# A change to a kernel

A Trainium2 kernel in raw Bass. Each change is traced through the code before it is run; then its result is given, and at the end why.

## The inputs

From the reference program:

~~~python
D_MODEL = 2048
BATCH = 1
SEQ = 256
DEPTH = 1
DEC_BATCH = 8
DEC_SEQ = 8
PAST_LEN = 2048
PAGE_SIZE = 128
MIX_WIDTH = D_MODEL
POOL_WIDTH = MIX_WIDTH // 2
POOL_WINDOWS = (2, 4, 8, 16)
POOL_GROUP = POOL_WIDTH // len(POOL_WINDOWS)
POOL_BUF = max(POOL_WINDOWS) - 1
RWKV_WIDTH = MIX_WIDTH - POOL_WIDTH
HEAD_DIM = 64
N_HEADS = RWKV_WIDTH // HEAD_DIM
DECAY_LORA = 64
AAA_LORA = 64
GATE_LORA = 160
SHIFT_WIDTH = 3 * RWKV_WIDTH + DECAY_LORA + AAA_LORA + GATE_LORA
PROJ_WIDTH = POOL_WIDTH + SHIFT_WIDTH
LNX_EPS = 64e-5
RMS_EPS = 1e-6
N_EXPERTS = 16
N_EXPERT_GROUPS = 4
EXPERTS_PER_GROUP = N_EXPERTS // N_EXPERT_GROUPS
TOP_K = 2
GROUP_SCORE_K = 2
D_EXPERT = D_MODEL // 2
MOE_BLOCK = 128
kernel_name = "hybrid_pool_rwkv7_moe_adaln_step"
~~~

The reference program's inputs, by name, type and shape:

~~~text
x_prompt: float32 [1, 256, 2048]
x_sample: float32 [8, 8, 2048]
state_wkv: float32 [1, 8, 16, 64, 64]
state_pool: float32 [1, 8, 15, 1024]
state_shift: float32 [1, 8, 3360]
c_prompt: float32 [1, 2048]
c_sample: float32 [8, 2048]
w_ada: float32 [1, 2048, 12288]
b_ada: float32 [1, 12288]
norm1_g: float32 [1, 2048]
norm2_g: float32 [1, 2048]
w_in: float32 [1, 2048, 4384]
w_pool: float32 [1, 4, 256, 256]
pool_scale: float32 [1, 1024]
mu_shift: float32 [1, 3360]
w0: float32 [1, 1024]
w2: float32 [1, 64, 1024]
a0: float32 [1, 1024]
a2: float32 [1, 64, 1024]
g2: float32 [1, 160, 1024]
k_k: float32 [1, 1024]
k_a: float32 [1, 1024]
r_k: float32 [1, 1024]
lnx_w: float32 [1, 1024]
lnx_b: float32 [1, 1024]
w_out: float32 [1, 2048, 2048]
w_router: float32 [2048, 16]
b_router: float32 [16]
w_gate: float32 [1, 16, 2048, 1024]
w_up: float32 [1, 16, 2048, 1024]
w_down: float32 [1, 16, 1024, 2048]
final_g: float32 [2048]
~~~

## The kernel

This version passes the check below. Parts that the changes do not touch are left out, as marked.

~~~python
from contextlib import ExitStack
import concourse.bass as bass
from concourse import mybir
from concourse.alu_op_type import AluOpType as ALU
ACT = mybir.ActivationFunctionType
AX = mybir.AxisListType
F32 = mybir.dt.float32
I32 = mybir.dt.int32
U32 = mybir.dt.uint32
P = 128
D = 2048
KT = D // P
# ... lines 13 to 24 left out
C = 64
# ... lines 26 to 30 left out
NE, NG, EPG = 16, 4, 4
FE = 1024
FT = FE // P
UNIT = 4096
SLOT = 64
MAXB = NE + (2 * T - 1) // SLOT
# ... lines 37 to 43 left out
def at(first, n=1):
    return slice(first, first + n) if isinstance(first, int) else bass.ds(first, n)
def earlier(eng, sem, turns, each=1):
    if not isinstance(turns, int) or turns > 0:
        eng.wait_ge(sem, turns * each)
class Order:
    def __init__(self, eng, sem, base=0):
        self.eng, self.sem, self.base, self.n = eng, sem, base, 0
    def did(self, ins):
        self.n += 1
        ins.then_inc(self.sem, 1)
        return ins
    def settle(self):
        self.eng.wait_ge(self.sem, self.base + self.n)
# ... lines 58 to 70 left out
def build(nc, A, O):
    ctx = ExitStack()
    with ctx:
        def sb(name, shape, dt=F32, scope=None):
            return (scope or ctx).enter_context(nc.sbuf_tensor(name, shape, dt))
        own = {}
        def sem(name, scope=None):
            handle = (scope or ctx).enter_context(nc.semaphore(name))
            own.setdefault(id(scope), []).append(handle)
            return handle
        PS = ctx.enter_context(nc.psum_tensor("PS", [P, 8, 512], F32))
# ... lines 82 to 110 left out
        ld_w = [sem(f"ld_w{j}") for j in range(4)]
        ld_wide = [sem(f"ld_wide{j}") for j in range(3)]
        s_wo = [sem(f"s_wo{j}") for j in range(4)]
        w_out = A["w_out"][0].rearrange("(k p) n -> p k n", p=P)
        wx = ring[:, 0:2 * P * KT].rearrange("p (j k n) -> p j k n", j=2, k=KT)
        s_wx = [sem(f"s_wx{j}") for j in range(2)]
        x_early = ring[:, 2 * P * KT:2 * P * KT + 3 * T].rearrange("p (k t) -> p k t", k=3)
        s_xe = sem("s_xe")
        zrow = silT[:, :, :].rearrange("p k n -> p (k n)")[:, 0:27 * NC9].rearrange("p (j c) -> p j c", j=27)
        shift_out = sem("shift_out")
        past_pe, past_ve, past_pool = (sem(n) for n in "past_pe past_ve past_pool".split())
        phase_a(nc, A, O, sb, sem, prep, locals())
# ... lines 123 to 125 left out
        phase_b(nc, A, O, sb, sem, heads, locals())
        clear(nc, own[id(heads)])
        heads.close()
        phase_mix(nc, A, O, sb, sem, locals())
def phase_a(nc, A, O, sb, sem, sc, G):
    PS, ident, eps, PT, bT, adaT, silT = (G[k] for k in "PS ident eps PT bT adaT silT".split())
# ... lines 132 to 135 left out
    with ExitStack() as es:
# ... lines 137 to 148 left out
        t_raw, raw_ev, raw_out = (sem(n, sc) for n in "t_raw raw_ev raw_out".split())
        ld_x = [sem(f"ld_x{i}", sc) for i in range(3)]
        ld_c, ld_s, ld_p, ld_b, ld_pool = (sem(n, sc) for n in "ld_c ld_s ld_p ld_b ld_pool".split())
        ld_a = [sem(f"ld_a{j}", sc) for j in range(3)]
        hlo_ok, w1_done = (sem(n, sc) for n in "hlo_ok w1_done".split())
        id_ready, prow_zero, cs_ready = (sem(n, sc) for n in "id_ready prow_zero cs_ready".split())
        t_par, t_c, t_s, t_pool, t_x, x_evac, ada_mm, ada_used = (
            sem(n, sc) for n in "t_par t_c t_s t_pool t_x x_evac ada_mm ada_used".split())
        ada_copied, ada_red, par_ev, c_ev, sq_done, sqrt_done, xs_done, gp_seq, ve_seq, sil_a, x_evac2 = (
            sem(n, sc) for n in "ada_copied ada_red par_ev c_ev sq_done sqrt_done xs_done gp_seq ve_seq sil_a x_evac2".split())
        block = es.enter_context(nc.Block())
        @block.sync
        def _(sp):
            sp.dma_start(crow[0:1, :], A["c_prompt"]).then_inc(ld_c, 16)
            sp.dma_start(crow[1:NC9, :], A["c_sample"]).then_inc(ld_c, 16)
            def unit(n):
                c0 = GROUPS[n // 4] * P
                if n >= 3:
                    sp.wait_ge(ada_used, n - 2)
                sp.dma_start(part[n % 3], w_ada4[n % 4, :, :, c0:c0 + 1024]).then_inc(ld_a[n % 3], 16)
# ... lines 169 to 189 left out
        def _(act):
# ... lines 191 to 205 left out
            for i, (t0, n) in enumerate(TILES):
                nc.scalar.activation(ss2[0:n, i:i + 1], ss[0:n, i:i + 1], ACT.Sqrt, bias=eps[0:n, 0:1],
                                     scale=1.0 / D).then_inc(sqrt_done, 1)
            for k in range(0, KT, 2):
                act.wait_ge(t_x, k + 1)
                nc.scalar.copy(hT[:, k, :], PS[:, 4 + k % 4, 0:T]).then_inc(x_evac, 1)
# ... lines 212 to 230 left out
        def _(pe):
# ... lines 232 to 246 left out
            def unit(n):
                if n % 4 == 0 and n:
                    pe.wait_ge(ada_copied, n // 4)
                pe.wait_ge(ld_a[n % 3], 16 * (n // 3) + 16)
                for k in range(4):
                    kt = 4 * (n % 4) + k
                    for c in range(2):
                        g = 2 * c + k % 2
                        m = nc.tensor.matmul(PS[32 * g:32 * g + 32, 0, :], silT[:, kt, :],
                                             part[n % 3][:, k, 512 * c:512 * c + 512], start=(kt < 2),
                                             stop=(kt >= KT - 2), skip_group_check=True)
                m.then_inc(ada_used, 1)
# ... lines 259 to 399 left out
def modulate(nc, ve, o, hT, gs, sh, here=None, done=None, ks=range(0, KT, 4)):
# ... lines 401 to 422 left out
def phase_b(nc, A, O, sb, sem, sc, G):
    PS, ident, eps, PT, bT, adaT, silT, catT = (G[k] for k in "PS ident eps PT bT adaT silT catT".split())
# ... lines 425 to 430 left out
    with ExitStack() as es:
        t = lambda name, shape, dt=F32: sb(name, shape, dt, scope=sc)
        s = lambda names: [sem(n, None if n in ("ld_lora", "ld_sraw", "out_w", "out_p", "out_l", "out_m") else sc)
# ... lines 434 to 476 left out
        ld_a2 = [ld_a2, sem("ld_a3", sc)]
# ... lines 478 to 497 left out
        def states_out(eng, i, landed, rows=(0, 1)):
# ... lines 499 to 512 left out
        def masks(ve, o):
            ve.wait_ge(k_iota, 6)
            tt, ts = nc.vector.tensor_tensor, nc.vector.tensor_scalar
# ... lines 516 to 673 left out
        def _(pe):
# ... lines 675 to 683 left out
            def mixed(j, k, i, whole):
# ... lines 685 to 689 left out
                for r in (slice(0, P),) if whole else half:
                    nc.tensor.matmul(PS[r, j, 0:T], G["wo"][:, j, k, r], catT[:, k, :], start=(k == 0), stop=False,
                                     skip_group_check=True)
# ... lines 693 to 758 left out
            def pair(i, last):
# ... lines 760 to 767 left out
                def summed(bank, ones_, right):
                    for r in half:
                        m = nc.tensor.matmul(W[bank][r, 0:T], ones_[:, r], right[:, :], start=True, stop=True,
                                             skip_group_check=True)
# ... lines 772 to 814 left out
                def each(bank, left, right, start, stop, chunks=NCH):
                    for c in range(chunks):
                        for h, r in enumerate(half):
                            m = nc.tensor.matmul(W[bank][r, c * C:(c + 1) * C], left(c, h), right(c, h),
                                                 start=(start and c == 0), stop=(stop and c == chunks - 1),
                                                 skip_group_check=True)
# ... lines 821 to 849 left out
                for h, r in enumerate(half):
                    m = nc.tensor.matmul(W[2][r, 4 * C:5 * C], sgy[:, 1, :], ident[:, r], start=False, stop=False,
                                         skip_group_check=True)
                m.then_inc(t_g, 1)
                for h, r in enumerate(half):
                    nc.tensor.matmul(W[3][r, 4 * C:5 * C], ident[:, r], sgy[:, 0, :], start=True, stop=False,
                                     skip_group_check=True)
                ada(i, 1, 1)
                pe.wait_ge(bd_ok, 6 * i + 6)
                for c in range(4):
# ... lines 860 to 882 left out
                    for h, r in enumerate(half):
                        m = nc.tensor.matmul(W[1][r, 0:C], bkt[:, c, r], uv[:, c, r], start=True, stop=True,
                                             skip_group_check=True)
# ... lines 886 to 922 left out
            for k in range(KT - 1):
                nc.tensor.matmul(PS[:, 3, 0:T], G["wo"][:, 3, k, :], catT[:, k, :], start=(k == 0), stop=False,
                                 skip_group_check=True)
# ... lines 926 to 928 left out
        def _(act):
            act.wait_ge(k_zero, 1)
            for q in range(8):
# ... lines 932 to 943 left out
                nc.scalar.copy(plast[:, q % 2, :], bank[:, T - P:T]).then_inc(pool_in, 1)
                act.wait_ge(pool_in, q + 1)
                act.sem_inc(pre_ev, 1)
                if q == 5:
                    act.wait_ge(t_pt, 4)
                    nc.scalar.copy(ptok[:, :], PS[:, 3, :]).then_inc(ptok_ev, 1)
# ... lines 950 to 954 left out
            nc.scalar.copy(ptok[:, :], PS[:, 3, :]).then_inc(ptok_ev, 1)
# ... lines 956 to 961 left out
            def pair(i, last):
# ... lines 963 to 983 left out
                nc.scalar.copy(gg[:, :], W[3][:, 0:T]).then_inc(lev, 1)
# ... lines 985 to 1001 left out
                nc.scalar.copy(asum[:, :], PS[:, 3, :]).then_inc(a_cp, 1)
                act.wait_ge(t_tok, i + 1)
                nc.scalar.copy(bkt[:, :, :].rearrange("p c j -> p (c j)"), span(2, 5 * P)).then_inc(tok_ev, 1)
# ... lines 1005 to 1010 left out
                nc.scalar.copy(sgy[:, :, :].rearrange("p x t -> p (x t)"), W[3][:, 0:P]).then_inc(sg_ev, 1)
                for c in range(4):
                    now = slice(0, 5, 4) if c == 0 else slice(c, c + 1)
                    act.wait_ge(t_g, 4 * i + c + 1)
                    nc.scalar.copy(gs_[:, now, :], cut(W[2][:, 0:T])[:, now, :]).then_inc(g_ev, 1)
                    act.wait_ge(t_u, 4 * i + c + 1)
                    nc.scalar.copy(uv[half[1], now, half[1]], cut(W[0][:, 0:T])[half[1], now, :]).then_inc(u_ev2, 1)
                    if c == 1:
                        act.wait_ge(a_half, 4 * i + 4)
                        act.wait_ge(a_turn, 2 * i + 1)
                        nc.scalar.copy(asum[:, :], PS[:, 3, :]).then_inc(a_cp, 1)
                act.wait_ge(t_y, i + 1)
                nc.scalar.copy(yw[:, :], W[3][:, 0:T]).then_inc(yt_ev, 1)
# ... lines 1024 to 1029 left out
                nc.scalar.copy(pout[:, :], W[2][0:C, 0:P]).then_inc(so_ev, 1)
                nc.scalar.copy(sout[:, :, :].rearrange("p b j -> p (b j)"), W[1]).then_inc(so_ev, 1)
# ... lines 1032 to 1041 left out
        def _(ve):
# ... lines 1043 to 1086 left out
            def first(i, o):
# ... lines 1088 to 1090 left out
            first(0, o)
            o.settle()
            base = o.n
            def pair(i, last):
# ... lines 1095 to 1174 left out
                for n in range(1, LEVELS + 1):
# ... lines 1176 to 1186 left out
                    elif n == 3:
# ... lines 1188 to 1191 left out
                        if not last:
                            first(i + 1, o)
                nc.vector.scalar_tensor_tensor(out=rk[:, :], in0=zr[:, :], scalar=pc[:, K_RK:K_RK + 1], in1=k2[:, :],
                                               op0=ALU.mult, op1=ALU.mult).then_inc(rk_ok, 1)
                for c in range(4):
# ... lines 1197 to 1200 left out
                    end = lam[:, C * c + C - 1:C * c + C]
                    if c == 0:
                        nc.vector.tensor_scalar(st[:, :], W[1][:, 0:C], end, None, ALU.mult).then_inc(st_ok, 1)
                    else:
                        nc.vector.scalar_tensor_tensor(out=st[:, :], in0=W[1][:, 0:C], scalar=end, in1=stl[:, :],
# ... lines 1206 to 1248 left out
            with ve.Fori(1, PAIRS - 1) as i:
                pair(i, False)
            pair(PAIRS - 1, True)
def phase_mix(nc, A, O, sb, sem, G):
    PS, ident, eps, PT, adaT, catT, ring, wo, w_out, s_wo, past_pe, past_pool, ld_w = (
        G[k] for k in "PS ident eps PT adaT catT ring wo w_out s_wo past_pe past_pool ld_w".split())
    x2 = sb("x2", [P, 3, D])
    h2 = sb("h2", [P, 3, D])
# ... lines 1257 to 1259 left out
    nine = slice(C, C + NC9)
    gtr = x2[nine, 2, :]
    xt_dram, gate_dram, x_early, s_xe = (G[k] for k in "xt_dram gate_dram x_early s_xe".split())
    chosen, scores, sel, wts, dest = (sb(n, [P, 3, NE]) for n in "chosen scores sel wts dest".split())
# ... lines 1264 to 1270 stand in the diff
    token9 = sb("token9", [P, 3, NC9])
    ss4 = sb("ss4", [P, 3, 4])
    ssq = sb("ssq", [P, 8])
    cat = catT[:, :, :].rearrange("p k t -> p (k t)")
    gtm = cat[:, 0:2 * D].rearrange("p (v n) -> p v n", v=2)
    (s_x, s_br, s_rt, o_own, p_own, u_wo, gated, x2t_ok, ht_ok, t_back, xr_ev, sq_t, acc_ok, t_ss, ss_ok,
     sd_ok, t_rt, rt_ev, t_sb, sb_ev, t_sr, sr_ev, t_lg, lg_ok, sc_ok, t_hb, hb_ev, ch_ok, t_pos, k_own, a_own,
     s_fg, s_fin, y_out, t_gt, s_ev, gt_ev, rz, t_sh, sh_ev, t_pb, pb_ev, g_out, s_gt, be_ok) = (
        sem("m_" + n) for n in ("s_x s_br s_rt o_own p_own u_wo gated x2t_ok ht_ok t_back xr_ev sq_t acc_ok t_ss "
                                "ss_ok sd_ok t_rt rt_ev t_sb sb_ev t_sr sr_ev t_lg lg_ok sc_ok t_hb hb_ev ch_ok t_pos "
                                "k_own a_own s_fg s_fin y_out t_gt s_ev gt_ev rz t_sh sh_ev t_pb pb_ev g_out s_gt be_ok").split())
    (pick_ok, t_pk, xs_ev, t_xt, xt_ev, act_ev, up_ev, t_at, at_ev, dn_ev, pw_ok, t_pw, pw_ev, t_sc, sc_ev,
     x_ok, p2, w_own, sq_ok, f_own, fin_own, yg_ok, xd_ok, xs0_ev, xt0_ev) = (
# ... lines 1284 to 1289 stand in the diff
    w_down = A["w_down"][0].rearrange("e (q p k) n -> e q p (k n)", q=4, p=P)
    def load_unit(eng, e, u):
        src = (w_gate, w_up)[u % 2][at(e), u // 2] if u < 8 else w_down[at(e), u - 8]
        eng.dma_start(ring[:, (u % 6) * UNIT:(u % 6 + 1) * UNIT], src.rearrange("e p n -> p (e n)")).then_inc(ld_e[u % 6], 16)
    shrow = ring[0:NC9, 3 * UNIT:3 * UNIT + 27 * P]
    def unit(u, n):
        return ring[:, (u % 6) * UNIT:(u % 6 + 1) * UNIT].rearrange("p (k n) -> p k n", n=n)
    def gather(pe, b, rows9=None):
        pe.wait_ge(pick_ok, b + 1)
        for i, (t0, n) in enumerate(TILES):
            m = nc.tensor.matmul(PS[nine, 7, 0:SLOT], token9[0:n, i, :], pick[0:n, i, :], start=(i == 0), stop=(i == 2))
        m.then_inc(t_pb, 1)
        for i in range(3):
            if i == 2:
                pe.wait_ge(pb_ev, b + 1)
                if rows9 is not None:
                    pe.wait_ge(rows9, 4)
            for c in range(4):
                m = nc.tensor.matmul(PS[C * (c % 2):C * (c % 2) + C, 4 + c // 2, :], pick[:, i, :], hrow[:, c, i, :],
                                     start=(i == 0), stop=(i == 2), skip_group_check=True)
        m.then_inc(t_pk, 1)
    def picked_shift(ve, b):
        ve.wait_ge(t_pb, b + 1)
        nc.vector.tensor_copy(pick[nine, 2, :], PS[nine, 7, 0:SLOT]).then_inc(pb_ev, 1)
    def picks(ve, b):
        earlier(ve, t_pk, b)
        for i in range(3):
            ts_ = nc.vector.tensor_scalar(pick2[:, i, :], slotf[:, :], d01[:, 0, i:i + 1], None, ALU.is_equal)
        ts_.then_inc(p2, 1)
        ve.wait_ge(p2, 2 * b + 1)
        for i, (t0, n) in enumerate(TILES):
            m = nc.vector.scalar_tensor_tensor(out=pick[0:n, i, :], in0=slotf[0:n, :], scalar=d01[0:n, 1, i:i + 1],
                                               in1=pick2[0:n, i, :], op0=ALU.is_equal, op1=ALU.add)
        m.then_inc(pick_ok, 1)
        ve.wait_ge(pick_ok, b + 1)
        nc.vector.tensor_scalar(slotf[:, :], slotf[:, :], float(SLOT), None, ALU.add).then_inc(p2, 1)
        ve.wait_ge(p2, 2 * b + 2)
# ... lines 1327 to 1335 left out
    sum4 = mt("sum4", [P, NE])
    pairT = cat[:, 2 * D:2 * D + KT * (32 + NC9)].rearrange("p (k c) -> p k c", k=KT)
    sb4, srt = mt("sb4", [P, NE]), mt("srt", [P, 3, NE])
# ... lines 1339 to 1344 left out
    lower, first, steps = mt("lower", [P, EPG, EPG]), mt("first", [P, NG]), mt("steps", [P, T // SLOT])
    count = mt("count", [P, NE])
    flat = over[:, :, :, :].rearrange("p a e j -> p (a e j)")
    full = flat[:, 0:NE * (T // SLOT)].rearrange("p (e k) -> p e k", e=NE)
    near, far = (flat[:, n:n + 3 * NE].rearrange("p (i e) -> p i e", i=3) for n in (96, 144))
    small = mt("small", [P, 16, 3])
    nb = mt("nb", [P, 4, NE])
    browt = mt("browt", [P, NE])
    be = sqb[0:1, :, :].rearrange("p j t -> p (j t)")[:, 0:32 * NE].rearrange("p (b e) -> p b e", b=32)
# ... lines 1354 to 1359 left out
    logit = mt("logit", [P, 3, NE])
# ... lines 1361 to 1363 left out
    def mix_sync(sp):
        sp.dma_start(mg[:, 3:KT, :], xt_dram[:, 3 * T:KT * T].rearrange("p (k t) -> p k t", t=T)).then_inc(s_x, 16)
        sp.wait_ge(rz, 1)
        sp.dma_start(wrt[:, :, 0:NE], A["w_router"].rearrange("(k p) e -> p k e", p=P)).then_inc(s_rt, 16)
        sp.dma_start(browt[:, :], A["b_router"].partition_broadcast(P)).then_inc(s_br, 16)
        for n in range(6, KT):
# ... lines 1370 to 1378 left out
            elif n in (10, 11, 13):
                if n == 11:
                    sp.wait_ge(u_wo, 6)
                elif n == 13:
# ... lines 1383 to 1387 left out
    def mix_gpsimd(pool):
# ... lines 1389 to 1398 left out
        own(nc.gpsimd.memset(hflat[:, 960 + KT * T:3 * D], 0.0))
# ... lines 1400 to 1425 left out
        for g in range(NG):
            own(nc.gpsimd.memset(first[:, g:g + 1], float(NG - g)))
# ... lines 1428 to 1438 left out
    def mix_tensor(pe):
        def product(g, j):
# ... lines 1441 to 1450 left out
            if n < 4:
                for h in range(2):
                    r = slice(64 * h, 64 * h + 64)
                    m = nc.tensor.matmul(PS[r, j, 0:T], w[:, KT - 1, r], catT[:, KT - 1, :], start=False,
                                         stop=True, skip_group_check=True)
# ... lines 1456 to 1461 left out
        def router(g, tiles=range(4)):
            pe.wait_ge(ht_ok, 4 * g + tiles[-1] + 1)
            for j in tiles:
                m = nc.tensor.matmul(PS[32 * j:32 * j + 32, 7, 0:T], wrt[:, 4 * g + j, :], hT[:, 4 * g + j, :],
                                     start=(g == 0), stop=(4 * g + j >= KT - 5), skip_group_check=True)
            if g == 3:
                m.then_inc(t_rt, 1)
        def shifts(first, last):
            for j in range(first, last):
# ... lines 1471 to 1557 left out
        nc.tensor.matmul(PS[:, 1, 112:160], ones[:, :], picked, start=True, stop=True, skip_group_check=True
# ... lines 1559 to 1568 left out
        gather(pe, 0, s_ev)
    def mix_scalar(act):
        nc.scalar.activation(ssq[:, 3:4], eps[:, 0:1], ACT.Sqrt)
        for h, (first, last) in enumerate(((0, 16), (16, 27))):
            act.wait_ge(t_sh, h + 1)
            nc.scalar.copy(shrow[:, first * P:last * P], PS[0:NC9, 4:8, :].rearrange("p c n -> p (c n)")
                           [:, 0:(last - first) * P]).then_inc(sh_ev, 1)
# ... lines 1576 to 1582 left out
        def rows(g):
            act.wait_ge(t_back, g + 1)
            for i, (t0, n) in enumerate(TILES):
                nc.scalar.copy(x2[0:n, i, 512 * g:512 * g + 512], PS[0:n, 4 + i, :]).then_inc(xr_ev, 1)
# ... lines 1587 to 1589 left out
        nc.scalar.copy(sb4[:, :], PS[:, 7, 320:336]).then_inc(sb_ev, 1)
        act.wait_ge(t_sr, 1)
        nc.scalar.copy(srt[:, :, :].rearrange("p i e -> p (i e)"), PS[:, 7, 336:384]).then_inc(sr_ev, 1)
# ... lines 1593 to 1600 left out
        nc.scalar.copy(rlg[0:96, 0:T], PS[0:96, 7, 0:T])
        nc.scalar.copy(rlg[96:P, 0:T], PS[96:P, 7, 0:T]).then_inc(rt_ev, 1)
        square(15)
        act.wait_ge(t_ss, 1)
        nc.scalar.activation(ssq[:, 4:7], PS[:, 4:7, 0:1].rearrange("p i o -> p (i o)"), ACT.Sqrt, bias=eps[:, 0:1], scale=1.0 / D
                             ).then_inc(ss_ok, 1)
        nc.scalar.activation(ssq[:, 7:8], eps[:, 0:1], ACT.Sigmoid)
        act.wait_ge(lg_ok, 1)
        nc.scalar.activation(scores[:, :, :], logit[:, :, :], ACT.Sigmoid).then_inc(sc_ok, 1)
        for q, (is_h, i, c) in enumerate(ROWS):
            n = TILES[i][1]
            act.wait_ge(t_hb, 3 * (q // 3) + 3)
            if is_h:
                m = nc.scalar.activation(hrow[0:n, c, i, :], PS[0:n, HB[q % 6], :], ACT.Copy, scale=ssq[0:n, 4 + i:5 + i])
            else:
                m = nc.scalar.copy(x2[0:n, i, 512 * c:512 * c + 512], PS[0:n, HB[q % 6], :])
            m.then_inc(hb_ev, 1)
        for c in range(4):
            act.wait_ge(t_gt, c + 1)
            nc.scalar.copy(hrow[nine, c, 2, :], PS[0:NC9, SB[c], :]).then_inc(s_ev, 1)
        for c in range(4):
            nc.scalar.copy(gtr[:, 512 * c:512 * c + 512], PS[32:32 + NC9, SB[c], :]).then_inc(gt_ev, 1)
    def mix_vector(ve):
        o = Order(ve, o_own)
        tt, ts = nc.vector.tensor_tensor, nc.vector.tensor_scalar
# ... lines 1626 to 1628 left out
        step(ts(gs2[:, :, :], adaT[:, SC_M:SC_M + KT, :], 1.0, None, ALU.add))
        step(tt(gs2[:, :, :], gs2[:, :, :], PT[:, R_G2:R_G2 + KT].unsqueeze(2).broadcast_to([P, KT, NC9]), ALU.mult))
        o.did(nc.vector.tensor_reduce(sum4[:, :], ident[:, :].rearrange("p (g e) -> p e g", g=4)[:, 0:NE, :], AX.X,
# ... lines 1632 to 1635 left out
        for n in range(KT):
# ... lines 1637 to 1649 left out
            o.did(ts(hT[:, n, 0:NP_TOK], out[:, 0:NP_TOK], gs2[:, n, 0:1], None, ALU.mult))
# ... lines 1651 to 1653 left out
        step(nc.vector.reciprocal(ssq[:, 4:7], ssq[:, 4:7]))
        ve.wait_ge(t_lg, 1)
        ve.wait_ge(sr_ev, 1)
        step(tt(logit[:, :, :], PS[:, 0:3, 0:NE],
                ssq[:, 4:7].unsqueeze(2).broadcast_to([P, 3, NE]), ALU.mult))
# ... lines 1659 to 1662 left out
        step(tt(sel[:, :, :], scores[:, :, :], browt[:, :].unsqueeze(1).broadcast_to([P, 3, NE]), ALU.add))
# ... lines 1664 to 1690 left out
        step(tt(eq, eq, first[:, :].unsqueeze(1).broadcast_to([P, 3, NG]), ALU.mult))
# ... lines 1692 to 1702 left out
        step(ts(small[:, 2, :], small[:, 2, :], 1e-37, None, ALU.max))
        step(nc.vector.reciprocal(small[:, 2, :], small[:, 2, :]))
        step(tt(wts[:, :, :], wts[:, :, :], small[:, 2, :].unsqueeze(2).broadcast_to([P, 3, NE]), ALU.mult))
        ve.wait_ge(t_pos, 1)
        step(nc.vector.tensor_reduce(count[:, :], PS[:, 1, 112:160].rearrange("p (i e) -> p e i", i=3), AX.X, ALU.add))
        step(tt(full[:, :, :], count[:, :].unsqueeze(2).broadcast_to([P, NE, T // SLOT]),
                steps[:, :].unsqueeze(1).broadcast_to([P, NE, T // SLOT]), ALU.is_gt))
# ... lines 1710 to 1712 left out
        step(ts(nb[:, 2, :], nb[:, 2, :], float(SLOT), None, ALU.mult))
        step(tt(dest[:, :, :], PS[:, 1, 64:112].rearrange("p (i e) -> p i e", e=NE),
                nb[:, 2, :].unsqueeze(1).broadcast_to([P, 3, NE]), ALU.add))
        big = 8192.0
        o.did(nc.vector.scalar_tensor_tensor(out=near[:, :, :], in0=dest[:, :, :], scalar=-big, in1=chosen[:, :, :],
                                             op0=ALU.add, op1=ALU.mult))
        o.did(nc.vector.scalar_tensor_tensor(out=far[:, :, :], in0=dest[:, :, :], scalar=1.0, in1=chosen[:, :, :],
                                             op0=ALU.add, op1=ALU.mult))
# ... lines 1721 to 1724 left out
        o.did(ts(d01[:, 0, :], d01[:, 0, :], big, None, ALU.add))
        o.did(ts(d01[:, 1, :], d01[:, 1, :], -1.0, None, ALU.add))
        o.settle()
        picks(ve, 0)
        picked_shift(ve, 0)
        o.did(tt(be[:, :, :], nb[0:1, 1, :].unsqueeze(1).broadcast_to([1, 32, NE]),
                 bnum[:, :].unsqueeze(2).broadcast_to([1, 32, NE]), ALU.is_le))
        o.did(tt(odd[:, :], bnum[:, 0:32:2], nb[0:1, 1, NE - 1:NE].broadcast_to([1, 16]), ALU.is_lt))
        for v, k in ((near, 0), (far, 1)):
            o.did(tt(v[:, :, :], dest[:, :, :], d01[:, k, :].unsqueeze(2).broadcast_to([P, 3, NE]), ALU.is_equal))
        o.settle()
        o.did(nc.vector.tensor_reduce(bef[:, :], be[:, :, :], AX.X, ALU.add))
        o.did(nc.vector.tensor_reduce(npair[:, 1:2], odd[:, :], AX.X, ALU.add))
        for v in (near, far):
# ... lines 1739 to 1750 stand in the diff
    with ExitStack() as es:
        t = lambda name, shape: sb(name, shape, scope=es)
        xs = t("xs", [P, 2, 512])
        xt = t("xt", [P, KT, SLOT])
        sgt = t("sgt", [P, FE // 2])
        att = t("att", [P, FT // 2, 2, SLOT])
        pw = t("pw", [P, 2, 3, SLOT])
        pwt = t("pwt", [P, T])
        ysb = t("ysb", [P, 4, 512])
        tmp = t("tmp", [P, 2, 512])
        fg = h2[:, 0, :]
# ... lines 1762 to 1767 stand in the diff
        last = [(i, *TILES[i], c) for i in (2, 0, 1) for c in range(4)]
        LB = (2, 3, 0, 1, 6, 7)
        ysg = ring[:, 0:D].rearrange("p (c n) -> p c n", c=4)
        @block.sync
        def _(sp):
            mix_sync(sp)
            for u in range(6, 12):
                sp.wait_ge(used[u % 6], 1)
                load_unit(sp, 0, u)
            sp.wait_ge(be_ok, 1)
            n = blocks(sp)
            with sp.Fori(1, n) as b:
                e = sp.value_load(bei[0:1, bass.ds(b, 1)], min_val=0, max_val=NE - 1)
# ... lines 1781 to 1789 stand in the diff
            for h in range(2):
                sp.wait_ge(s_fin, 3 + h)
                sp.dma_start(O["y_prompt"][0, P:2 * P, h * D // 2:(h + 1) * D // 2],
                             x2[:, 1, h * D // 2:(h + 1) * D // 2]).then_inc(y_out, 16)
            sp.wait_ge(y_out, 64)
        @block.tensor
        def _(pe):
            mix_tensor(pe)
            def gather_turn(b):
                pe.wait_ge(xs_ev, b + 1)
                for q in range(2):
                    for m_ in range(4):
                        m = nc.tensor.transpose(PS[:, 6 + q, m_ * P:(m_ + 1) * P], xs[:, q, m_:512:4], ident[:, :])
                m.then_inc(t_xt, 1)
            def send_back(j, r):
                i, t0, n_, c = back[r]
                if r == 0:
                    pe.wait_ge(dn_ev, j * 2)
                    pe.wait_ge(pw_ev, j * 2)
# ... lines 1809 to 1815 stand in the diff
                    for c in range(2):
                        u = 2 * q + c
                        pe.wait_ge(ld_e[u % 6], 32 * b + 16 * (u // 6) + 16)
                        for k in range(4):
                            for g in range(2):
                                m = nc.tensor.matmul(PS[C * g:C * g + C, c, :], xt[:, 4 * q + k, :],
                                                     unit(u, FE)[:, k, 512 * g:512 * g + 512],
                                                     start=(q == 0 and k == 0), stop=(q == 3 and k == 3),
                                                     skip_group_check=True)
                            if k == 3:
                                m.then_inc(used[u % 6], 1)
                            step = 4 * q + 2 * c + k // 2
                            if k % 2 and 1 <= step <= NBK and h == 0 and not isinstance(j, int):
# ... lines 1829 to 1842 stand in the diff
                for i in range(3):
                    m = nc.tensor.matmul(PS[side[h], 2, i * P:(i + 1) * P], pw[:, 0, i, :], ident[:, :],
# ... lines 1845 to 1861 stand in the diff
            gather_turn(0)
            pe.wait_ge(xt0_ev, 1)
            experts(0, 0)
# ... lines 1865 to 1879 stand in the diff
                    pe.wait_ge(xd_ok, r - 9)
                nc.tensor.matmul(PS[0:n_, LB[r % 6], :], pwt[:, t0:t0 + n_], (ysb if i == 2 else ysg)[:, c, :], start=True,
                                 stop=True).then_inc(t_sc, 1)
        @block.scalar
        def _(act):
            mix_scalar(act)
            def gather_out(b):
# ... lines 1887 to 1903 stand in the diff
                m.then_inc(dn_ev, 1)
            act.wait_ge(t_pk, 1)
            nc.scalar.copy(xs[:, 0, :], PS[:, 4, :]).then_inc(xs_ev, 1)
            act.wait_ge(t_xt, 1)
            nc.scalar.copy(xt[:, 8:16, :].rearrange("p (h m) s -> p m h s", h=2),
                           PS[:, 7, :].rearrange("p (m h s) -> p m h s", m=4, h=2)).then_inc(xt0_ev, 1)
            experts(0, 0)
# ... lines 1911 to 1919 stand in the diff
                    act.wait_ge(x_ok, n * NBK + r + 3)
                else:
                    act.wait_ge(xd_ok, r - 3)
                nc.scalar.activation(h2[0:n_, 1, 512 * c:512 * c + 512], x2[0:n_, i, 512 * c:512 * c + 512], ACT.Square,
                                     accum_out=ss4[0:n_, i, c:c + 1]).then_inc(sq_ok, 1)
                if c == 3:
                    act.wait_ge(f_own, r // 4 + 1)
                    nc.scalar.activation(ssq[0:n_, 4 + i:5 + i], ssq[0:n_, i:i + 1], ACT.Sqrt, bias=eps[0:n_, 0:1],
                                         scale=1.0 / D).then_inc(a_own, 1)
        @block.vector
        def _(ve):
            mix_vector(ve)
            def turned(b):
                ve.wait_ge(t_xt, b + 1)
                for q in range(2):
                    m = nc.vector.tensor_copy(xt[:, 8 * q:8 * q + 8, :].rearrange("p (h m) s -> p m h s", h=2),
                                              PS[:, 6 + q, :].rearrange("p (m h s) -> p m h s", m=4, h=2))
                m.then_inc(xt_ev, 1)
            def gated_rows(b, r):
                i, t0, n_, c = back[r]
                ve.wait_ge(t_sc, NBK * b + r + 1)
# ... lines 1941 to 1959 stand in the diff
            ve.wait_ge(t_xt, 1)
            nc.vector.tensor_copy(xt[:, 0:8, :].rearrange("p (h m) s -> p m h s", h=2),
                                  PS[:, 6, :].rearrange("p (m h s) -> p m h s", m=4, h=2)).then_inc(xt_ev, 1)
            experts(0, 0)
# ... lines 1964 to 1972 stand in the diff
                ve.wait_ge(sq_ok, 4 * at_ + 4)
                o.did(nc.vector.tensor_reduce(ssq[0:n_, i:i + 1], ss4[0:n_, i, :], AX.X, ALU.add))
            def inverse(at_, i):
                n_ = TILES[i][1]
                ve.wait_ge(a_own, at_ + 1)
                nc.vector.reciprocal(ssq[0:n_, 4 + i:5 + i], ssq[0:n_, 4 + i:5 + i]).then_inc(fin_own, 1)
                ve.wait_ge(fin_own, at_ + 1)
            def finish(i, lo, hi):
                n_ = TILES[i][1]
                xx = x2[0:n_, i, lo:hi]
                nc.vector.scalar_tensor_tensor(out=xx, in0=xx, scalar=ssq[0:n_, 4 + i:5 + i], in1=fg[0:n_, lo:hi],
                                               op0=ALU.mult, op1=ALU.mult).then_inc(s_fin, 1)
# ... lines 1985 to 1995 stand in the diff
                    nc.vector.tensor_tensor(tmp[0:n_, r % 2, :], PS[0:n_, LB[r % 6], :], gtm[0:n_, 1, 512 * c:512 * c + 512],
                                            ALU.mult).then_inc(sc_ev, 1)
                else:
                    xx = x2[0:n_, i, 512 * c:512 * c + 512]
                    nc.vector.tensor_tensor(xx, xx, PS[0:n_, LB[r % 6], :], ALU.add).then_inc(xd_ok, 1)
                if r == 8:
                    squares(0, 2)
# ... lines 2003 to 2009 stand in the diff
            squares(2, 1)
            inverse(2, 1)
            for h in range(2):
                finish(1, h * D // 2, (h + 1) * D // 2)
        @block.gpsimd
        def _(pool):
# ... lines 2016 to 2040 left out
            def add(b, r):
                i, t0, n_, c = back[r]
                pool.wait_ge(sc_ev, NBK * b + r + 3)
                xx = x2[0:n_, i, 512 * c:512 * c + 512]
                nc.gpsimd.tensor_tensor(xx, xx, tmp[0:n_, r % 2, :], ALU.add).then_inc(x_ok, 1)
            weights(0)
            weights(1)
            with pool.Fori(1, n) as j:
                for r in range(NBK):
                    add(j, r)
                weights(j * 2)
                weights(j * 2 + 1)
            for r in range(4):
                c = last[r][3]
# ... lines 2055 to 2060 stand in the diff
OUTPUTS = [("y_prompt", (1, NP_TOK, D)), ("y_sample", (NB, NL, D)), ("wkv_p", (1, 1, RW // HD, HD, HD)),
           ("pool_p", (1, 1, BUF, PW)), ("shift_p", (1, 1, SH)), ("wkv_s", (1, NB, RW // HD, HD, HD)),
           ("pool_s", (1, NB, BUF, PW)), ("shift_s", (1, NB, SH))]
def kernel(**inputs):
# ... lines 2065 to 2074 left out
~~~

## The check

Each version is built for the chip and then run in the instruction-level simulator with its race detector on. The run must end, and the outputs must be finite and agree with the reference within bounds. A version can fail by a data race, a semaphore race, a deadlock, NaN or inf, wrong values, a read of memory that it has not written, or a refusal by the build. The simulator fills memory that was never written with NaN and refuses most reads of bytes that still belong to an earlier tile.

## Change 1, to the kernel above

~~~diff
--- before.py
+++ after.py
@@ -1264,7 +1264,7 @@
     d01 = sb("d01", [P, 2, 3])
     w01 = sb("w01", [P, 2, 3])
     bei = sb("bei", [1, 64], I32)
-    odd, npair = sb("odd", [1, 16]), sb("npair", [1, 2])
+    odd, npair = sb("odd", [1, 16]), sb("npair", [1, 3])
     slotf, slotw = sb("slotf", [P, SLOT]), sb("slotw", [P, SLOT])
     pick = sb("pick", [P, 3, SLOT])
     pick2 = sb("pick2", [P, 3, SLOT])
@@ -1284,6 +1284,7 @@
         sem("e_" + n) for n in ("pick_ok t_pk xs_ev t_xt xt_ev act_ev up_ev t_at at_ev dn_ev pw_ok t_pw pw_ev "
                                 "t_sc sc_ev x_ok p2 w_own sq_ok f_own fin_own yg_ok xd_ok xs0_ev xt0_ev").split())
     ld_e = [sem(f"ld_e{j}") for j in range(6)]
+    dn_half, yl_ev, p_fin = (sem("e_" + n) for n in "dn_half yl_ev p_fin".split())
     used = [sem(f"used{j}") for j in range(6)]
     w_gate = A["w_gate"][0].rearrange("e (q p k) n -> e q p (k n)", q=4, p=P)
     w_up = A["w_up"][0].rearrange("e (q p k) n -> e q p (k n)", q=4, p=P)
@@ -1739,12 +1740,13 @@
             o.did(tt(v[:, :, :], v[:, :, :], wts[:, :, :], ALU.mult))
         o.settle()
         o.did(ts(npair[:, 0:1], npair[:, 1:2], 2.0, None, ALU.mult))
+        o.did(ts(npair[:, 2:3], npair[:, 1:2], -1.0, None, ALU.add))
         o.did(ts(bef[:, :], bef[:, :], float(NE - 1), None, ALU.min))
         for v, k in ((near, 0), (far, 1)):
             o.did(nc.vector.tensor_reduce(w01[:, k, :], v[:, :, :], AX.X, ALU.add))
         o.settle()
         o.did(nc.vector.tensor_copy(bei[:, 0:32], bef[:, :]))
-        o.did(nc.vector.tensor_copy(bei[:, 32:34], npair[:, :]))
+        o.did(nc.vector.tensor_copy(bei[:, 32:35], npair[:, :]))
         o.settle()
         ve.sem_inc(be_ok, 1)
     mixing.close()
@@ -1762,6 +1764,7 @@
         block = es.enter_context(nc.Block())
         blocks = lambda eng: eng.value_load(bei[0:1, 32:33], min_val=NE, max_val=MAXB + 1)
         pairs = lambda eng: eng.value_load(bei[0:1, 33:34], min_val=NE // 2, max_val=(MAXB + 1) // 2)
+        before_last = lambda eng: eng.value_load(bei[0:1, 34:35], min_val=NE // 2 - 1, max_val=(MAXB + 1) // 2 - 1)
         side = [slice(C * h, C * h + C) for h in range(2)]
         back = [(i, t0, n, c) for i, (t0, n) in enumerate(TILES) for c in range(4)]
         NBK = len(back)
@@ -1781,9 +1784,10 @@
                 for u in range(12):
                     sp.wait_ge(used[u % 6], 2 * b + u // 6)
                     load_unit(sp, e, u)
-            sp.wait_ge(t_pk, n + 1)
+            sp.wait_ge(t_pk, n)
             sp.dma_start(fg, A["final_g"].partition_broadcast(P)).then_inc(s_fg, 16)
             sp.wait_ge(s_fin, 1)
+            sp.wait_ge(p_fin, 2)
             sp.dma_start(O["y_sample"].rearrange("b l d -> (b l) d"), x2[0:C, 2, :]).then_inc(y_out, 16)
             sp.wait_ge(s_fin, 2)
             sp.dma_start(O["y_prompt"][0, 0:P], x2[:, 0, :]).then_inc(y_out, 16)
@@ -1809,7 +1813,7 @@
                 pe.wait_ge(sc_ev, NBK * j + r + 1)
                 nc.tensor.matmul(PS[0:n_, 2 + r % 2, :], pwt[:, t0:t0 + n_], ysb[:, c, :], start=True,
                                  stop=True).then_inc(t_sc, 1)
-            def experts(j, h):
+            def experts(j, h, end=False):
                 b = j * 2 + h
                 pe.wait_ge(xt_ev, b + 1)
                 for q in range(4):
@@ -1829,14 +1833,16 @@
                                 send_back(j, step - 1)
                 if h == 1:
                     pe.wait_ge(dn_ev, b)
-                gather(pe, b + 1)
+                if not end:
+                    gather(pe, b + 1)
                 pe.wait_ge(act_ev, 2 * b + 2)
                 pe.sem_inc(past_pe, 1)
                 for f in range(FT // 2):
                     m = nc.tensor.transpose(PS[:, 3, f * P:(f + 1) * P],
                                             sgt[:, 256 * (f // 2) + f % 2:256 * (f // 2) + 256:2], ident[:, :])
                 m.then_inc(t_at, 1)
-                gather_turn(b + 1)
+                if not end:
+                    gather_turn(b + 1)
                 pe.wait_ge(pw_ok, b + 1)
                 pe.wait_ge(sc_ev, NBK * j + NBK + 2)
                 pe.sem_inc(past_pe, 1)
@@ -1845,17 +1851,22 @@
                                          start=(i == 0), stop=(i == 2), skip_group_check=True)
                 m.then_inc(t_pw, 1)
                 pe.wait_ge(at_ev, b + 1)
-                pe.wait_ge(xs_ev, b + 2)
+                if not end:
+                    pe.wait_ge(xs_ev, b + 2)
                 for q in range(4):
                     u = 8 + q
                     pe.wait_ge(ld_e[u % 6], 32 * b + 32)
-                    for k in range(2):
-                        for c in range(4):
-                            m = nc.tensor.matmul(PS[C * (c % 2):C * (c % 2) + C, 4 + c // 2, :],
-                                                 att[:, 2 * (q % 2) + k, q // 2, :],
-                                                 unit(u, D)[:, k, 512 * c:512 * c + 512],
-                                                 start=(q == 0 and k == 0), stop=(q == 3 and k == 1),
-                                                 skip_group_check=True)
+                    order = [(k, c) for k in range(2) for c in range(4)]
+                    if end and q == 3:
+                        order = [(k, c) for v in range(2) for k in range(2) for c in (2 * v, 2 * v + 1)]
+                    for k, c in order:
+                        m = nc.tensor.matmul(PS[C * (c % 2):C * (c % 2) + C, 4 + c // 2, :],
+                                             att[:, 2 * (q % 2) + k, q // 2, :],
+                                             unit(u, D)[:, k, 512 * c:512 * c + 512],
+                                             start=(q == 0 and k == 0), stop=(q == 3 and k == 1),
+                                             skip_group_check=True)
+                        if end and q == 3 and (k, c) == (1, 1):
+                            m.then_inc(dn_half, 1)
                     m.then_inc(used[u % 6], 1)
             pe.sem_inc(t_sc, NBK)
             pe.wait_ge(xs0_ev, 1)
@@ -1865,15 +1876,18 @@
             experts(0, 1)
             pe.wait_ge(be_ok, 1)
             n = pairs(pe)
-            with pe.Fori(1, n) as j:
+            final = before_last(pe)
+            with pe.Fori(1, final) as j:
                 experts(j, 0)
                 experts(j, 1)
-            pe.wait_ge(dn_ev, n * 2)
+            experts(final, 0)
+            experts(final, 1, True)
             pe.wait_ge(pw_ev, n * 2)
-            pe.wait_ge(xt_ev, n * 2 + 1)
             for r, (i, t0, n_, c) in enumerate(last):
-                if r == 4:
-                    pe.wait_ge(yg_ok, 3)
+                if r < 4:
+                    pe.wait_ge(yl_ev, r + 1)
+                elif r == 4:
+                    pe.wait_ge(yg_ok, 5)
                 if 6 <= r < 10:
                     pe.wait_ge(sc_ev, n * NBK + r - 3)
                 elif r >= 10:
@@ -1887,17 +1901,25 @@
                 act.wait_ge(t_pk, b + 1)
                 nc.scalar.copy(xs[:, 0, :], PS[:, 4, :])
                 nc.scalar.copy(xs[:, 1, :], PS[:, 5, :]).then_inc(xs_ev, 1)
-            def experts(j, h):
+            def experts(j, h, end=False):
                 b = j * 2 + h
                 act.wait_ge(used[7 % 6], 2 * b + 2)
                 earlier(act, t_at, b)
                 nc.scalar.activation(sgt[:, :], PS[:, 0, :], ACT.Sigmoid).then_inc(up_ev, 1)
-                gather_out(b + 1)
+                if not end:
+                    gather_out(b + 1)
                 act.wait_ge(t_at, b + 1)
                 nc.scalar.copy(att[:, :, :, :].rearrange("p f g s -> p (f g s)"), PS[:, 3, :]).then_inc(at_ev, 1)
                 act.wait_ge(t_pw, b + 1)
                 act.wait_ge(t_sc, NBK * j + NBK)
                 nc.scalar.copy(pwt[side[h], :], PS[side[h], 2, 0:T]).then_inc(pw_ev, 1)
+                if end:
+                    act.wait_ge(dn_half, 1)
+                    for c in range(4):
+                        if c == 2:
+                            act.wait_ge(yg_ok, 3)
+                        nc.scalar.copy(ysb[side[h], c, :], PS[side[c % 2], 4 + c // 2, :]).then_inc(yl_ev, 1)
+                    return
                 act.wait_ge(used[11 % 6], 2 * b + 2)
                 for c in range(2):
                     m = nc.scalar.copy(ysb[side[h], c::2, :], PS[side[c], 4:6, :])
@@ -1911,9 +1933,12 @@
             experts(0, 1)
             act.wait_ge(be_ok, 1)
             n = pairs(act)
-            with act.Fori(1, n) as j:
+            final = before_last(act)
+            with act.Fori(1, final) as j:
                 experts(j, 0)
                 experts(j, 1)
+            experts(final, 0)
+            experts(final, 1, True)
             nc.scalar.activation(ssq[:, 7:8], eps[:, 0:1], ACT.Sqrt)
             for r, (i, t0, n_, c) in enumerate(last):
                 if i == 2:
@@ -1941,19 +1966,22 @@
                 ve.wait_ge(x_ok, NBK * b + r + 1)
                 nc.vector.tensor_tensor(tmp[0:n_, r % 2, :], PS[0:n_, 2 + r % 2, :],
                                         gtm[0:n_, i // 2, 512 * c:512 * c + 512], ALU.mult).then_inc(sc_ev, 1)
-            def experts(j, h):
+            def experts(j, h, end=False):
                 b = j * 2 + h
-                picks(ve, b + 1)
+                if not end:
+                    picks(ve, b + 1)
                 if h == 0 and not isinstance(j, int):
                     ve.wait_ge(s_gt, 16 * NC9)
                     for r in range(NBK):
                         gated_rows(j, r)
-                picked_shift(ve, b + 1)
+                if not end:
+                    picked_shift(ve, b + 1)
                 ve.wait_ge(up_ev, b + 1)
                 nc.vector.tensor_tensor(sgt[:, :], sgt[:, :], PS[:, 0, :], ALU.mult).then_inc(act_ev, 1)
                 ve.wait_ge(act_ev, 2 * b + 1)
                 nc.vector.tensor_tensor(sgt[:, :], sgt[:, :], PS[:, 1, :], ALU.mult).then_inc(act_ev, 1)
-                turned(b + 1)
+                if not end:
+                    turned(b + 1)
             ve.sem_inc(sc_ev, 2 + NBK)
             ve.wait_ge(t_pk, 1)
             nc.vector.tensor_copy(xs[:, 1, :], PS[:, 5, :]).then_inc(xs0_ev, 1)
@@ -1964,9 +1992,12 @@
             experts(0, 1)
             ve.wait_ge(be_ok, 1)
             n = pairs(ve)
-            with ve.Fori(1, n) as j:
+            final = before_last(ve)
+            with ve.Fori(1, final) as j:
                 experts(j, 0)
                 experts(j, 1)
+            experts(final, 0)
+            experts(final, 1, True)
             o = Order(ve, f_own)
             def squares(at_, i):
                 n_ = TILES[i][1]
@@ -1985,11 +2016,16 @@
             prompt = gtm[:, 0, :].rearrange("p (c n) -> p c n", c=4)
             ve.wait_ge(used[0], n * 4)
             nc.vector.tensor_tensor(ysg[side[0], :, :], ysb[side[0], :, :], prompt[side[0], :, :], ALU.mult).then_inc(yg_ok, 1)
-            ve.wait_ge(dn_ev, n * 2)
-            for c in range(2):
-                nc.vector.tensor_tensor(ysg[side[1], c::2, :], PS[side[c], 4:6, :], prompt[side[c], c::2, :], ALU.mult
-                                        ).then_inc(yg_ok, 1)
+            def last_gated(first):
+                for c in (first, first + 1):
+                    nc.vector.tensor_tensor(ysg[side[1], c, :], PS[side[c % 2], 4 + c // 2, :], prompt[side[c % 2], c, :],
+                                            ALU.mult).then_inc(yg_ok, 1)
+            ve.wait_ge(used[5], n * 4)
+            last_gated(2)
             for r, (i, t0, n_, c) in enumerate(last):
+                if r == 2:
+                    ve.wait_ge(yl_ev, 2)
+                    last_gated(0)
                 ve.wait_ge(t_sc, n * NBK + r + 1)
                 if i == 2:
                     ve.wait_ge(x_ok, n * NBK + r + 1)
@@ -2003,7 +2039,7 @@
                 if r == 9:
                     inverse(0, 2)
                     ve.wait_ge(s_fg, 16)
-                    finish(2, 0, D)
+                    finish(2, D // 2, D)
                     squares(1, 0)
             inverse(1, 0)
             finish(0, 0, D)
@@ -2055,6 +2091,12 @@
                 pool.wait_ge(sc_ev, n * NBK + r + 3)
                 xx = x2[0:C, 2, 512 * c:512 * c + 512]
                 nc.gpsimd.tensor_tensor(xx, xx, tmp[0:C, r % 2, :], ALU.add).then_inc(x_ok, 1)
+            pool.wait_ge(fin_own, 1)
+            pool.wait_ge(s_fg, 16)
+            xx = x2[0:C, 2, 0:D // 2]
+            nc.gpsimd.tensor_scalar(xx, xx, ssq[0:C, 6:7], None, ALU.mult).then_inc(p_fin, 1)
+            pool.wait_ge(p_fin, 1)
+            nc.gpsimd.tensor_tensor(xx, xx, fg[0:C, 0:D // 2], ALU.mult).then_inc(p_fin, 1)
 INPUTS = ["x_prompt", "x_sample", "state_wkv", "state_pool", "state_shift", "c_prompt", "c_sample", "w_ada", "b_ada",
           "norm1_g", "norm2_g", "w_in", "w_pool", "pool_scale", "mu_shift", "w0", "w2", "a0", "a2", "g2", "k_k", "k_a",
           "r_k", "lnx_w", "lnx_b", "w_out", "w_router", "b_router", "w_gate", "w_up", "w_down", "final_g"]
~~~

### Trace

1. Hunks in order.
 - `npair` grows to `[1, 3]`.
 - Three semaphores are added: `dn_half`, `yl_ev`, `p_fin`.
 - `npair[:, 2:3]` takes pairs minus 1, and `bei[:, 32:35]` is copied.
 - `before_last` loads `bei[0:1, 34:35]`.
 - Sync: `t_pk` is awaited at `n`, not `n + 1`, before `fg`; `p_fin` at 2 is awaited before `y_sample`.
 - Tensor: with `end`, no gather, no turn and no `xs_ev` wait. The last down projection orders its q = 3 matmuls by bank (4, then 5). The last pair is peeled out of the loop, and the `dn_ev` and `xt_ev` waits after it go.
 - Scalar: the last block copies `ysb` chunk by chunk.
 - Vector: the last block skips `picks`, `picked_shift` and `turned`; `last_gated` is split by bank; `finish(2, ...)` covers half the columns.
 - GpSimd scales the other half.

2. Runtime numbers. Pairs n lies in 8..13 (MAXB = 16 + 639//64 = 25), so `final` is 7..12, inside the stated bounds. `npair[:, 1:2]` is reduced before an `o.settle()`, then column 2 is written, and another settle precedes the copy into `bei[:, 32:35]`. Each engine that loads it first waits for `be_ok`. `final` is a loaded value, so `not isinstance(j, int)` stays true and `send_back` and `gated_rows` still run for j = final.

3. Gather counts. Blocks run 0..2n-1. `gather(pe, 0, s_ev)` gives `t_pk` 1, and blocks 0..2n-2 add one each, for a total of 2n. Sync's own `n` is `blocks` = 2n, so `sp.wait_ge(t_pk, n)` is reachable, and it follows the last gather. If `hrow` overlaps `fg` (its allocation is left out), no printed gather reads it later.

4. Is `xt` ready for the last block? `pe.wait_ge(xt_ev, b + 1)` with b = 2n-1 asks for 2n. `turned(2n-1)` in `experts(final, 0)` supplies it. That wait also covers banks 6 and 7, which `LB` reuses at r = 4, 5, so dropping the later wait for 2n+1 leaves no open reader.

5. Banks 4 and 5 before the last down projection. Their former contents are the down result of block 2n-2, read by Scalar under `dn_ev`. The kept line `if h == 1: pe.wait_ge(dn_ev, b)` asks for 2n-1, which block 2n-2 provides. No gather writes these banks in between.

6. Split of the last down projection. At q = 3 the order is (0,0),(0,1),(1,0),(1,1),(0,2),(0,3),(1,2),(1,3). `dn_half` sits on (1,1), when both halves of bank 4 are final. The Trainium skill's TensorE page says matmuls start and end in program order, so the increment covers the earlier ones. `start` and `stop` are per (q, k) and unchanged in effect; bank 5 opened at q = 0.

7. Do Scalar and Vector meet in one bank? Scalar reads bank 4 for c = 0, 1 while Tensor writes bank 5. Vector waits `used[5]` at 4n. Units 5 and 11 give 2 per block over 2n blocks, so 4n is the last matmul of unit 11. Vector then reads bank 5 in `last_gated(2)` while Scalar may still be in bank 4. Scalar enters bank 5 only after `yg_ok` 3 (1 + 2). Vector enters bank 4 only after `yl_ev` 2. The banks are swapped under handshakes, so no same-bank pair is left loose.

8. Can that handshake lock? Vector's `yg_ok` 3 needs only Tensor's unit 11, which needs nothing from the Scalar chunk copies. Tensor r = 0, 1 need `yl_ev` 1, 2. Vector consumes r = 0, 1, then at r = 2 waits `yl_ev` 2 and runs `last_gated(0)`, taking `yg_ok` to 5. Scalar's c = 2, 3 need only 3. Tensor r = 2, 3 need `yl_ev` 3, 4; r = 4 needs `yg_ok` 5. All are reachable.

9. Vector's first tail multiply reads `ysb[side[0]]`, written by Scalar in block 2n-2. Formerly `picked_shift` and `turned` of the skipped block waited on Tensor work issued after the `dn_ev` wait. That chain is gone, and `used[0]` at 4n comes from unit 6, before Tensor's `dn_ev` wait. Does an order remain? In `experts(final, 1)` Vector waits `up_ev` 2n, put on a Scalar sigmoid that follows the `ysb` copies on the same queue. The PSUM page calls the ScalarE queue strict FIFO and says that engine-attached updates fire on completion. The code leans on the same thing in `gather_out`, where one `xs_ev` covers two copies. The sigmoid's completion follows the copies', so the read is ordered.

10. `ysg` lies in ring slot 0. Unit 6 is its last user, and `used[0]` at 4n closes that; sync loads stop at block 2n-1.

11. Tensor tail operands. `ysb` side 0: `dn_ev` 2n-1 was already awaited. Side 1: `yl_ev` r + 1, chunk by chunk in c order, matching `last`'s first four entries. `pwt`: `pw_ev` 2n. Bank 3 was drained under `at_ev` 2n; banks 0 and 1 under `act_ev` 4n. The removed `dn_ev` 2n would now never arrive, since `end` returns before that increment; no printed wait still asks for it.

12. `ysb[side[1]]` overwritten too early? Scalar waits `t_sc` at 12·final + 12 beforehand. With the initial 12 plus 12 for each j = 1..final, that means the last `send_back` is done. The tail's `n * NBK + r + 1` then continues the same count; `sc_ev` likewise stands at 2 + 12n.

13. Values: old chunk `c::2` from `PS[side[c], 4:6]` is chunk 2·bank + c; new `PS[side[c % 2], 4 + c // 2]` is identical. The Vector op has one PSUM and one SBUF input, which is legal.

14. GpSimd half. `fin_own` 1 follows `inverse(0, 2)`, which follows all four squares of tile 2, so Scalar no longer reads `x2[0:C, 2]`. `ssq` column 6 is 4 + 2, and later rows use columns 4 and 5. `s_fg` covers `fg`. The two operations are separated by `pool.wait_ge(p_fin, 1)`. Vector writes columns D/2 onward only, and sync needs both `s_fin` 1 and `p_fin` 2. All operands are in SBUF; a per-partition scalar from `ssq` is an ordinary operand. Whether the left-out GpSimd lines already use such a form cannot be seen.

15. GpSimd's `weights` calls still cover n pairs and its `add` loop j = 1..n-1, matching `t_pw` and `sc_ev`, whose counts did not change. Its left-out waits are not judged.

16. Weighing: no fault followed. The riskiest new access is Vector's read of `ysb[side[0]]` after the removed chain, closed by `ve.wait_ge(up_ev, b + 1)`. Next is the bank 4/5 exchange, closed by `yg_ok` 3 and `yl_ev` 2. The forecast is that the version passes.

Verdict before the run: it passes the check (chance of passing: 85 in 100).

### Result

The version passed the check. It also gave the right result on a Trainium2 chip.

## Why change 1 passed

A near version failed with a data race:

~~~text
PsumBankConflict: PSUM bank conflict (core 0): Activation READ(PS) and the earlier DVE READ(PS) both use PSUM bank 4, partitions 0-31, and nothing orders them: the earlier instruction is DVE instruction #1245 and engine Activation is only synchronized with DVE instructions through #1243.
Prior Instruction I-6692 : DVE TensorTensor wait:S[e_dn_half]>=1 out=[dt.float32@ring_set+1572864:[[24576, 64], [1, 512]]] in=[dt.float32@PS_set+2048:[[4096, 64], [1, 512]], dt.float32@catT_set:[[5120, 64], [1, 512]]] op=AluOpType.mult  update:S[e_yg_ok]++1
[cut]
~~~

From that version to this one:

~~~diff
--- before.py
+++ after.py
@@ -1887,6 +1887,6 @@
                 if r < 4:
                     pe.wait_ge(yl_ev, r + 1)
-                elif r < 8:
-                    pe.wait_ge(yg_ok, r - 2)
+                elif r == 4:
+                    pe.wait_ge(yg_ok, 5)
                 if 6 <= r < 10:
                     pe.wait_ge(sc_ev, n * NBK + r - 3)
@@ -1915,7 +1915,8 @@
                 nc.scalar.copy(pwt[side[h], :], PS[side[h], 2, 0:T]).then_inc(pw_ev, 1)
                 if end:
+                    act.wait_ge(dn_half, 1)
                     for c in range(4):
-                        if c % 2 == 0:
-                            act.wait_ge(*((dn_half, 1), (used[11 % 6], 2 * b + 2))[c // 2])
+                        if c == 2:
+                            act.wait_ge(yg_ok, 3)
                         nc.scalar.copy(ysb[side[h], c, :], PS[side[c % 2], 4 + c // 2, :]).then_inc(yl_ev, 1)
                     return
@@ -2016,10 +2017,14 @@
             ve.wait_ge(used[0], n * 4)
             nc.vector.tensor_tensor(ysg[side[0], :, :], ysb[side[0], :, :], prompt[side[0], :, :], ALU.mult).then_inc(yg_ok, 1)
-            for c in range(4):
-                if c % 2 == 0:
-                    ve.wait_ge(*((dn_half, 1), (used[5], n * 4))[c // 2])
-                nc.vector.tensor_tensor(ysg[side[1], c, :], PS[side[c % 2], 4 + c // 2, :], prompt[side[c % 2], c, :], ALU.mult
-                                        ).then_inc(yg_ok, 1)
+            def last_gated(first):
+                for c in (first, first + 1):
+                    nc.vector.tensor_tensor(ysg[side[1], c, :], PS[side[c % 2], 4 + c // 2, :], prompt[side[c % 2], c, :],
+                                            ALU.mult).then_inc(yg_ok, 1)
+            ve.wait_ge(used[5], n * 4)
+            last_gated(2)
             for r, (i, t0, n_, c) in enumerate(last):
+                if r == 2:
+                    ve.wait_ge(yl_ev, 2)
+                    last_gated(0)
                 ve.wait_ge(t_sc, n * NBK + r + 1)
                 if i == 2:
~~~

The easiest place to break is the exchange of the last block's banks 4 and 5, which both Scalar and Vector read. Reads collide too: the Trainium skill's PSUM page counts ScalarE read with VectorE read in one bank and quadrant as a collision, and the checker's message reports such a pair.

In the near version both engines began at bank 4 on the same `dn_half` increment, with no wait between them. The message names Vector's multiply from `PS_set+2048` (2048 / 512 = bank 4, chunk 0), waiting `S[e_dn_half]>=1`. The Activation read is not printed by instruction; it is likely the `ysb` copy of chunk 0. Whether that version fails on a chip is not run.

Here Vector starts in bank 5: `ve.wait_ge(used[5], n * 4)`, then `last_gated(2)`. Scalar starts in bank 4 after `act.wait_ge(dn_half, 1)` and enters bank 5 only after `act.wait_ge(yg_ok, 3)`: one increment from the prompt multiply and two from bank 5. Vector enters bank 4 only after `ve.wait_ge(yl_ev, 2)`, when Scalar's two bank 4 copies are done. The handshake cannot lock, because the first increments on each side wait for nothing from the other's second half.

The trace in hindsight. The forecast was right. Step 7 decided it, with step 8 ruling out a lock; both recount correctly: `used[5]` reaches 4n, `yg_ok` 3 is 1 + 2, and `yl_ev` 2 covers chunks 0 and 1. Step 9 infers completion order from Scalar's FIFO queue; the checker accepts the read it covers. The result also settles, for this checker and this run, step 14's doubt about the GpSimd form and step 15's unseen GpSimd waits, which rested on left-out lines. The chip run gave the right result as well.

To carry over. When a change releases two engines separately on parts of one matmul result, list which PSUM bank each reads at each moment, reads against reads included. One shared "data ready" increment does not order the two readers; look for a wait from each on the other before they swap banks.
